# A change to a kernel

A Trainium2 kernel in raw Bass. Each change is traced through the code before it is run; then its result is given, and at the end why.

## The inputs

From the reference program:

~~~python
D_MODEL = 2048
BATCH = 1
SEQ = 512
DEPTH = 1
GRID_W = 64
CTX_LEN = 256
D_POOL = 1024
POOL_WINDOWS = (2, 4, 8, 16)
N_POOL_GROUPS = 4
POOL_GROUP = D_POOL // N_POOL_GROUPS
HG_HEADS = 8
HG_DK = 128
HG_DV = 128
HG_WIDTH = HG_HEADS * HG_DK
CHUNK = 64
N_BRANCH = 2
IN_COLS = D_POOL + 5 * HG_WIDTH + N_BRANCH * D_MODEL
N_EXPERTS = 16
N_EXPERT_GROUPS = 4
EXPERTS_PER_GROUP = N_EXPERTS // N_EXPERT_GROUPS
TOP_K = 2
D_EXPERT = 512
MOE_BLOCK = 128
EPS = 1e-6
kernel_name = 'hybrid_pool_hgrn2_moe_dit'
_drawn_inputs = setup_inputs
def setup_inputs(seed: int = 0) -> dict:
    key = jax.random.key(seed)
    ks = jax.random.split(key, 22)
    D = D_MODEL
    nrm = lambda k, shape, s: jax.random.normal(k, shape, jnp.float32) * s
    return {
        'x': nrm(ks[0], (BATCH, SEQ, D), 1.0),
        'c': nrm(ks[1], (BATCH, D), 1.0),
        'ctx': nrm(ks[2], (BATCH, CTX_LEN, D), 1.0),
        'c_ctx': nrm(ks[3], (D,), 1.0),
        'w_ada': nrm(ks[4], (DEPTH, D, 6 * D), 0.5 * D ** -0.5),
        'b_ada': nrm(ks[5], (DEPTH, 6 * D), 0.01),
        'norm1_w': 1.0 + nrm(ks[6], (DEPTH, D), 0.02),
        'norm2_w': 1.0 + nrm(ks[7], (DEPTH, D), 0.02),
        'w_in': nrm(ks[8], (DEPTH, D, IN_COLS), D ** -0.5),
        'w_pool_group': nrm(ks[9], (DEPTH, N_POOL_GROUPS, POOL_GROUP, POOL_GROUP), POOL_GROUP ** -0.5),
        'pool_scale': 1.0 + nrm(ks[10], (DEPTH, D_POOL), 0.02),
        'hg_norm_w': 1.0 + nrm(ks[11], (DEPTH, HG_WIDTH), 0.02),
        'lb_logits': nrm(ks[12], (2, DEPTH, HG_WIDTH), 0.1),
        'w_branch_pool': nrm(ks[13], (DEPTH, D_POOL, D), D_POOL ** -0.5),
        'w_branch_hgrn': nrm(ks[14], (DEPTH, HG_WIDTH, D), HG_WIDTH ** -0.5),
        'w_out': nrm(ks[15], (DEPTH, D, D), D ** -0.5),
        'w_router': nrm(ks[16], (D, N_EXPERTS), D ** -0.5),
        'router_bias': nrm(ks[17], (N_EXPERTS,), 0.01),
        'w_e1': nrm(ks[18], (DEPTH, N_EXPERTS, D, D_EXPERT), D ** -0.5),
        'w_e3': nrm(ks[19], (DEPTH, N_EXPERTS, D, D_EXPERT), D ** -0.5),
        'w_e2': nrm(ks[20], (DEPTH, N_EXPERTS, D_EXPERT, D), D_EXPERT ** -0.5),
        'final_norm_w': 1.0 + nrm(ks[21], (D,), 0.02),
    }
def setup_inputs(seed=0):
    import zlib
    import numpy as np
    out = dict(_drawn_inputs(seed))
    spreads = {}
    factors = {'ctx': 8.0,
     'c_ctx': 7.549,
     'b_ada': 3.031,
     'norm1_w': 3.857,
     'norm2_w': 2.689,
     'pool_scale': 7.662,
     'hg_norm_w': 4.297,
     'final_norm_w': 2.759}
    for name, (base, spread) in spreads.items():
        noise = np.random.default_rng([zlib.crc32(name.encode()), seed]).standard_normal(out[name].shape)
        drawn = base * np.exp(spread * noise) if base else spread * noise
        out[name] = jnp.asarray(drawn.astype(out[name].dtype))
    for name, factor in factors.items():
        out[name] = (out[name] * factor).astype(out[name].dtype)
    return out
~~~

## The kernel

This version passes the check below. Parts that the changes do not touch are left out, as marked.

~~~python
from contextlib import ExitStack
import numpy as np
import concourse.bass as bass
from concourse import mybir
F32 = mybir.dt.float32
F32R = mybir.dt.float32r
I32 = mybir.dt.int32
U8 = mybir.dt.uint8
ALU = mybir.AluOpType
ACT = mybir.ActivationFunctionType
AX = mybir.AxisListType
ds = bass.ds
P = 128
D = 2048
KT = D // P
SEQ = 512
CTX = 256
NTOK = SEQ // P
# ... lines 19 to 29 left out
E = 16
GROUPS = 4
DX = 512
BLK = 128
NXTRA = 7
NBLK = E + NXTRA
# ... lines 36 to 38 left out
EH = 6
EP = 6
# ... lines 41 to 47 left out
    def did(self, ins):
        ins.then_inc(self.sem, 1)
        self.k += 1
# ... lines 51 to 65 left out
    def new(self, name, shape, dtype):
        size = int(np.prod(shape[1:])) * {F32: 4, F32R: 4, I32: 4, U8: 1}[dtype]
        at = self.at
        self.at += (size + 31) // 32 * 32
        assert self.at <= self.end, f"{name} does not fit: {self.at - self.end} bytes over"
        return self.nc.alloc_sbuf_tensor_at(name, shape, dtype, offset=at)
# ... lines 72 to 80 left out
    last = eng.tensor_tensor(k[:, :, b, :], k[:, :, b, :],
                             t[:, :, a].unsqueeze(2).to_broadcast([P, n, half]), ALU.mult)
    if T_next is not None:
        chain.did(last)
        last = eng.tensor_tensor(T_next, t[:, :, 0], t[:, :, 1], ALU.mult)
    return last
def build(nc, x, c, ctx_tokens, c_ctx, w_ada, b_ada, norm1_w, norm2_w, w_in, w_pool_group, pool_scale,
# ... lines 88 to 104 left out
    h2_d = nc.dram_tensor("h2_rows", [SEQ, D], F32).ap()
    y_d = nc.dram_tensor("block_outputs", [NBLK * BLK, D], F32).ap()
    stack = ExitStack()
    with stack:
# ... lines 109 to 117 left out
        iota = small.new("iota", [P, P], F32)
# ... lines 119 to 174 left out
        S = [rb.new("S_f", [P, NCH, P], F32), rb.new("S_b", [P, NCH, P], F32)]
# ... lines 176 to 234 left out
        table_i = keep.new("table_i", [P, NBLK + 1], I32)
# ... lines 236 to 241 left out
        part_sq = keep.new("part_sq", [P, NTOK, 4], F32)
        rt_small = keep.new("rt_small", [P, 16, E], F32)
        tb = Room(nc, base, 30, 42)
        in_block = tb.new("in_block", [P, 2 * NTOK, NBLK + 1], F32)
# ... lines 246 to 251 stand in the diff
        act_room = Room(nc, base, 30, 42)
        act_sig = act_room.new("act_sig", [P, DX], F32)
        act_u = act_room.new("act_u", [P, DX], F32)
        act = act_room.new("act", [P, DX], F32)
        eh = Room(nc, base, 42, 90)
        e_hi = eh.new("e_hi", [P, EH, UNIT], F32R)
        e_lo = eh.new("e_lo", [P, EH, UNIT], F32R)
        ex = Room(nc, base, 10, 30)
        xe_hi = ex.new("xe_hi", [P, KT, BLK], F32R)
        xe_lo = ex.new("xe_lo", [P, KT, BLK], F32R)
        actT_hi = ex.new("actT_hi", [P, 4, BLK], F32R)
        actT_lo = ex.new("actT_lo", [P, 4, BLK], F32R)
        xe = Room(nc, base, 162, 170).new("xe", [P, D], F32)
# ... lines 265 to 282 left out
                    own.did(last)
            return last
        ps = psum("ps", [P, 8, 512])
        ZA, ZB, BF, BB, BD, TR, OB, UB = range(8)
# ... lines 287 to 292 stand in the diff
        vec_in = sem("vec_in")
        x_in = [sem(f"x_in{i}") for i in range(3)]
        ada_in = [sem(f"ada_in{i}") for i in range(4)]
        vec_T, vecT_rdy, cs_rdy = sem("vec_T"), sem("vecT_rdy"), sem("cs_rdy")
# ... lines 297 to 341 left out
        sel_rdy, pos_mm, onehot_rdy, tab_mm, table_rdy = (sem(s) for s in (
            "sel_rdy", "pos_mm", "onehot_rdy", "tab_mm", "table_rdy"))
        e_in = raw_in
        gate_mm, y0_in = sem("gate_mm"), [sem(f"y0_in{i}") for i in range(2)]
        e_hi_done, e_split, e_units = sem("e_hi_done"), sem("e_split"), sem("e_units")
        xe_in, xe_T, xe_hi_rdy, xe_rdy = (sem(s) for s in (
            "xe_in", "xe_T", "xe_hi_rdy", "xe_rdy"))
        sg_rdy, u_rdy, act_rdy, act_T, actT_hi_rdy, actT_rdy = (sem(s) for s in (
            "sg_rdy", "u_rdy", "act_rdy", "act_T", "actT_hi_rdy", "actT_rdy"))
# ... lines 351 to 371 left out
        def ctx_bank(h, i):
            if h >= EARLY:
                return ps[:, i, 0:CTX]
# ... lines 375 to 380 left out
        def _(sp):
            sp.dma_start(ident[:], consts[:, 0:P]).then_inc(consts_in, 16)
            sp.dma_start(upper[:], consts[:, P:2 * P]).then_inc(consts_in, 16)
            sp.dma_start(iota[:], consts[:, 2 * P:3 * P]).then_inc(consts_in, 16)
# ... lines 385 to 485 left out
            for n in range(8):
# ... lines 487 to 494 left out
                if n == 6:
                    sp.wait_ge(xe_in, 16)
# ... lines 497 to 502 left out
            sp.wait_ge(table_rdy, 1)
# ... lines 504 to 515 left out
        def _(pe):
            mm = pe.matmul
            pe.sem_inc(units_done, 2)
            pe.sem_inc(e_units, EH)
# ... lines 520 to 746 left out
            def ada_sum(j):
                pe.wait_ge(ada2_free, j * 4 + 6)
                pe.wait_ge(row_rdy, j + 1)
                mm(ps[0:1, UB, :], ones[:, 0:1], acc[:], start=True, stop=True).then_inc(row_mm, 1)
# ... lines 751 to 759 left out
            def turn_x2(cb, t):
# ... lines 761 to 766 left out
                for j in range(4):
                    last = pe.transpose(ps[:, 4 + t % 2, j * P:(j + 1) * P],
                                        x2[:, t, cb * 512 + j * P:cb * 512 + (j + 1) * P], ident[:])
                last.then_inc(x2_T, 1)
            def part_logits(cb):
                pe.wait_ge(x2T_rdy, X2T + cb * 4 + 4)
                pe.wait_ge(ws_rdy, cb + 1)
                for j in range(4):
                    last = mm(ps[32 * j:32 * j + 32, 6, :], w_scaled[:, j, :], x2T[:, j, :], start=(cb == 0),
# ... lines 776 to 818 left out
            for t in range(NTOK):
                last = mm(ps[:, 0, t * E:(t + 1) * E], osq[:, t * P:(t + 1) * P], group_sum[:], start=True, stop=True)
            last.then_inc(lg_step, 1)
            pe.wait_ge(col_rdy, COL_EXACT)
# ... lines 823 to 829 stand in the diff
            mm(counts, upper_r[:], chosen, start=True, stop=False, skip_group_check=True)
            for s in range(1, NTOK + 1):
                last = mm(counts[:, s * E:], ones_r[:], chosen[:, 0:(NTOK + 1 - s) * E], start=False,
                          stop=(s == NTOK), skip_group_check=True)
            last.then_inc(pos_mm, 1)
            keep_busy(24)
            pe.wait_ge(onehot_rdy, 1)
            for n in range(2 * NTOK):
                last = mm(ps[:, 3, 0:NBLK + 1], slot_1[:, n, :], block_tok_r[:, n, :], start=(n == 0),
# ... lines 839 to 841 left out
            for z in range(2):
                for n in range(2 * NTOK):
                    last = mm(ps[:, 2, 0:NBLK + 1], slot_1[:, n, :], block_gate[:, z, n, :],
                              start=(z == 0 and n == 0), stop=(z == 1 and n == 2 * NTOK - 1))
            last.then_inc(gate_mm, 1)
            keep_busy(12)
            def e_unit(g, slot, parts):
                pe.wait_ge(e_split, g + (2 * EP + 1))
# ... lines 850 to 854 left out
                last.then_inc(e_units, 1)
            def up_unit(g, slot, q, b):
                e_unit(g, slot, [(b, kk, xe_hi[:, 2 * q + kk, :], xe_lo[:, 2 * q + kk, :],
                                   2 * q + kk == 0, 2 * q + kk == KT - 1) for kk in range(2)])
            def down_unit(g, slot, q):
                k = q // 2
                e_unit(g, slot, [(2 + 2 * (q % 2) + n, n, actT_hi[:, k, :], actT_lo[:, k, :], k == 0, k == 3)
                                  for n in range(2)])
# ... lines 863 to 872 stand in the diff
                pe.wait_ge(act_rdy, b + 1)
                for j in range(4):
                    last = pe.transpose(ps[:, 6, j * P:(j + 1) * P],
                                        act[:].rearrange("t (p k) -> t k p", k=4)[:, j, :], ident[:])
                last.then_inc(act_T, 1)
            def x_ready(b):
# ... lines 879 to 894 stand in the diff
                    if q == 8:
                        pe.wait_ge(act_rdy, e)
                    if q == 16:
                        pe.wait_ge(actT_rdy, e + 2)
                        pe.wait_ge(y_ev, e * 4)
                    if q < 16:
                        up_unit(g, (q + 4) % EH, q % 8, q // 8)
                    else:
                        down_unit(g, (q + 4) % EH, q - 16)
                    if q == 2:
                        turn_act(e - 1)
                    if 17 <= q <= 20:
                        turn_x(e + 1, q - 17)
            x_ready(E)
            turn_act(E - 1)
            pe.wait_ge(actT_rdy, E + 2)
            pe.wait_ge(y_ev, 4 * E)
            for q in range(8):
                down_unit(E * 24 - 8 + q, (q + 4) % EH, q)
            n_extra = pe.value_load(route_i[0:1, 7:8], min_val=0, max_val=NXTRA)
            with pe.Fori(0, NXTRA) as b:
                with pe.If(b < n_extra):
                    for part in range(4):
                        turn_x(b + (E + 1), part)
                    x_ready(b + (E + 1))
                    pe.wait_ge(u_rdy, b + E)
                    pe.wait_ge(act_rdy, b + E)
                    for q in range(16):
                        up_unit(b * 24 + (E * 24 + q), q % EH, q % 8, q // 8)
                    turn_act(b + E)
                    pe.wait_ge(actT_rdy, b + (E + 3))
                    pe.wait_ge(y_ev, b * 4 + 4 * (E + 1))
                    for q in range(8):
                        down_unit(b * 24 + (E * 24 + 16 + q), (q + 4) % EH, q)
                pe.nop()
        @block.scalar
        def _(act_e):
# ... lines 932 to 940 left out
            for r in range(0, NTOK + NCTX, 3):
# ... lines 942 to 949 left out
                for n in range(r, r + 3):
                    act_e.wait_ge(x_T, n + 1)
                    for g in (0, 2):
                        dst = xT_ctx[:, 4 * g:4 * g + 4, n * P:(n + 1) * P] if n < NCTX else \
                            xT_lat[:, 4 * g:4 * g + 4, (n - NCTX) * P:(n - NCTX + 1) * P]
                        act_e.copy(dst, bank(g).rearrange("p (j t) -> p j t", j=4)).then_inc(xT_act, 1)
            def hi(s, slot, hslot, uses):
                act_e.wait_ge(raw_in[slot], uses)
                act_e.wait_ge(units_done, s + 1)
                act_e.copy(w_hi[:, hslot, :], raw[:, slot, :]).then_inc(hi_done, 1)
            def mod_out(g):
# ... lines 961 to 963 left out
                for q in range(2):
                    last = act_e.copy(mod01_row[32 * q:32 * q + 2, g, :], ps[32 * q:32 * q + 2, OB + g, :])
                last.then_inc(mod_rdy, 1)
            def ctx_hi(n):
                act_e.wait_ge(h_rdy, n + (1 if n < CTX_PIECES // 2 else 5))
                act_e.copy(hc_hi[:, 2 * n:2 * n + 2, :], xT_ctx[:, 2 * n:2 * n + 2, :]).then_inc(h_hi, 1)
# ... lines 970 to 981 left out
            def ctx_copies(hd):
                act_e.wait_ge(ctx_state, hd + 1)
                act_e.wait_ge(c_v_T, hd + 1)
                act_e.copy(c_v[:].rearrange("p t v -> p (t v)"), ps[:, OB, CTX:2 * CTX]).then_inc(c_v_rdy, 1)
                act_e.wait_ge(c_kg_T, hd + 1)
                act_e.copy(c_kgT[:].rearrange("p z t k -> p (z t k)"), bank(UB)).then_inc(c_kgT_rdy, 1)
            def hl_hi_piece(n):
                act_e.wait_ge(h_rdy, n + (CTX_PIECES // 2 + 1 if n < CTX_PIECES // 2 else CTX_PIECES + 1))
                act_e.copy(hl_hi[:, 2 * n:2 * n + 2, :], xT_lat[:, 2 * n:2 * n + 2, :]).then_inc(h_hi, 1)
            for s in range(N_EARLY, U_H):
# ... lines 992 to 996 left out
                if half:
# ... lines 998 to 1005 left out
                    if i == 2:
                        if h >= 2:
                            act_e.wait_ge(c_v_T, h - 1)
                        act_e.copy(c_vT[:, h % 2, :], ctx_bank(h, 2)).then_inc(c_v_ev, 1)
# ... lines 1010 to 1027 left out
            def lat_scan(h, main, lag):
                hd = h - 1
                for u in range(H_U if main else 9):
                    if main:
# ... lines 1032 to 1056 left out
                        if u == 7:
# ... lines 1058 to 1060 left out
                            act_e.copy(vT_sb[:], bank(ZB)).then_inc(v_ev, 1)
# ... lines 1062 to 1065 left out
                        if u == 10:
# ... lines 1067 to 1069 left out
                            act_e.copy(v_sb[:].rearrange("p t v -> p (t v)"), bank(TR)).then_inc(v_rdy, 1)
# ... lines 1071 to 1114 left out
            def pool_hi(n):
                act_e.wait_ge(pg_ev, 2 * n + 2)
                act_e.copy(poolT_hi[:, 2 * n:2 * n + 2, :], poolT[:, 2 * n:2 * n + 2, :]).then_inc(h_hi, 1)
            def hg_hi_piece(n):
                act_e.wait_ge(hgw_rdy, 2 * n + 2)
                act_e.copy(hg_hi[:, 2 * n:2 * n + 2, :], hg[:, 2 * n:2 * n + 2, :]).then_inc(h_hi, 1)
# ... lines 1121 to 1140 left out
            def merged_hi(n):
                act_e.wait_ge(m_in[n], M_BASE[n] + 16)
                act_e.copy(m_hi[:, 2 * n:2 * n + 2, :], m_sb[:, 2 * n:2 * n + 2, :]).then_inc(h_hi, 1)
            def square(cb, prev, t):
                act_e.wait_ge(x2_rdy, cb * 4 + (4 * prev + 4 + t + 1))
                own.wait()
                if isinstance(cb, int):
# ... lines 1148 to 1152 left out
            def x2T_copy(cb, prev, t):
                act_e.wait_ge(x2_T, cb * 4 + (X2_T + 4 * prev + t + 1))
                act_e.wait_ge(part_mm, cb + prev)
                act_e.copy(x2T[:, :, t * P:(t + 1) * P], bank(4 + t % 2).rearrange("p (j t) -> p j t", j=4)
# ... lines 1157 to 1190 left out
            act_e.copy(osq[:], bank(6)).then_inc(lg_step, 1)
            act_e.wait_ge(lg_step, LG_RDY)
            activate(rt[:, 0, :], rt[:, 3, :], ACT.Sigmoid).then_inc(lg_step, 1)
            def e_hi_unit(g, n, uses):
                slot = n // 2 % EP
                act_e.wait_ge(e_in[slot], uses + E_BASE[slot])
                act_e.wait_ge(e_units, g + 1)
# ... lines 1198 to 1204 stand in the diff
                activate(act_sig[:], bank(0), ACT.Sigmoid).then_inc(sg_rdy, 1)
            def act_hi(b):
                act_e.wait_ge(act_T, b + 1)
                act_e.copy(actT_hi[:].rearrange("p k t -> p (k t)"), bank(6)).then_inc(actT_hi_rdy, 1)
            def gate_of(b):
                return gate_tab[:, b:b + 1] if isinstance(b, int) else gate_tab[:, ds(b, 1)]
            def y_copy(b, units):
                act_e.wait_ge(e_units, units)
                act_e.wait_ge(y_out, b * 32 + 16 * NTOK)
                for part in range(4):
                    activate(y_sb[:, part * 512:(part + 1) * 512], bank(2 + part), ACT.Copy, scale=gate_of(b)
                             ).then_inc(y_ev, 1)
            AHEAD = EH - 1
            for q in range(AHEAD):
                e_hi_unit(q, q, 16 * (q // 2 // EP + 1))
            act_e.wait_ge(table_rdy, 1)
            for part in range(4):
# ... lines 1222 to 1237 stand in the diff
                    n = q + AHEAD
                    e_hi_unit(e * 24 + (n - 8), n + 4, e * 32 + 16 * ((n // 2 + 2) // EP))
                    if q == 3:
                        act_hi(e - 1)
                    if q == 9:
                        act_e.wait_ge(e_units, e * 24 + EH)
                        sig1(e)
                    if q == 17:
                        act_e.wait_ge(e_units, e * 24 + (EH + 8))
                    if 18 <= q <= 21:
                        x_hi(e + 1, q - 18)
                y_copy(e - 1, e * 24 + (EH + 16))
            act_hi(E - 1)
            for q in range(AHEAD, 8):
                e_hi_unit(E * 24 - 8 + q, q + 4, E * 32 + 16 * ((q // 2 + 2) // EP))
            y_copy(E - 1, E * 24 + EH)
            n_extra = act_e.value_load(route_i[0:1, 7:8], min_val=0, max_val=NXTRA)
            with act_e.Fori(0, NXTRA) as b:
                with act_e.If(b < n_extra):
                    for part in range(4):
                        x_hi(b + (E + 1), part)
                    for q in range(24):
                        e_hi_unit(b * 24 + (24 * E + q), q, b * 32 + 16 * (2 * E + q // 2 // EP + 1))
                        if q == 10:
                            act_e.wait_ge(e_units, b * 24 + (24 * E + EH + 8))
# ... lines 1263 to 1265 left out
                    y_copy(b + E, b * 24 + (E * 24 + EH + 24))
# ... lines 1267 to 1276 left out
        def _(dve):
            own = Chain(dve, v_own)
            tt, ts, stt = dve.tensor_tensor, dve.tensor_scalar, dve.scalar_tensor_tensor
            for s, n in ((ctx_state, 1), (hg_rdy, 1), (ph_rdy, 1), (m_rdy, 1), (row_rdy, 1), (ada2_free, 2),
                         (w_ev, 4), (x2_rdy, 4), (m4_rdy, 1), (e_split, 2 * EP), (xe_rdy, 2), (actT_rdy, 2)):
# ... lines 1282 to 1292 left out
            tt(lb_tmp[:, 0, :], lb, lb, ALU.subtract).then_inc(lb_in, 1)
# ... lines 1294 to 1300 left out
            own.did(tt(lbv[:, 0], prob, prob, ALU.subtract))
            own.wait()
            own.did(ts(lbv[:, 1], lbv[:, 0], -1.0, 1.0, ALU.mult, ALU.add))
            for r in range(0, NTOK + NCTX, 3):
                dve.wait_ge(ssq_rdy, r // 3 + 1)
                ts(stat[:, 1, r:r + 3], stat[:, 0, r:r + 3], 1.0 / D, EPS, ALU.mult, ALU.add).then_inc(var_rdy, 1)
# ... lines 1307 to 1309 left out
                for n in range(r, r + 3):
                    ts(x_tok[:, n % 3, :], x_tok[:, n % 3, :], stat[:, 3, n:n + 1], None, ALU.mult).then_inc(xn_rdy, 1)
# ... lines 1312 to 1346 left out
            def ctx_lo(n):
                dve.wait_ge(h_hi, n + 1)
                dst, hi_, src = (a[:, 2 * n:2 * n + 2, :] for a in (hc_lo, hc_hi, xT_ctx))
                tt(dst, src, hi_.bitcast(F32), ALU.subtract).then_inc(h_split, 1)
# ... lines 1351 to 1375 left out
            def hl_lo_piece(n):
                dve.wait_ge(h_hi, CTX_PIECES + n + 1)
                tt(hl_lo[:, 2 * n:2 * n + 2, :], xT_lat[:, 2 * n:2 * n + 2, :],
                   hl_hi[:, 2 * n:2 * n + 2, :].bitcast(F32), ALU.subtract).then_inc(h_split, 1)
            def ctx_keys(h):
# ... lines 1381 to 1388 left out
                ts(c_kg[:, h % 2, 0, :], c_f[:, 0, :], -1.0, 1.0, ALU.mult, ALU.add).then_inc(ff_taken, 1)
# ... lines 1390 to 1425 left out
            def select(hd, idx):
                dve.wait_ge(lv_mm, hd * 8 + (idx + 1))
                if idx == 0:
                    tt(A[:], bank(BD).rearrange("p (c t) -> p c t", c=NCH),
                       ident[:].unsqueeze(1).to_broadcast([P, NCH, P]), ALU.mult).then_inc(lv_sel, 1)
# ... lines 1431 to 1463 left out
            def weigh(hd):
                ts(hg[:, hd, :], hg[:, hd, :], vecT[:, V_HG + hd:V_HG + hd + 1], None, ALU.mult).then_inc(hgw_rdy, 1)
            def lat_scan(h, main, lag):
                hd = h - 1
                for u in range(H_U if main else 11):
# ... lines 1469 to 1472 left out
                    if main:
# ... lines 1474 to 1485 left out
                        if u == 2:
# ... lines 1487 to 1489 left out
                            ts(KG[0], f_sb[0][:], -1.0, 1.0, ALU.mult, ALU.add).then_inc(kf_rdy, 1)
# ... lines 1491 to 1514 left out
                    if lag:
# ... lines 1516 to 1521 left out
                        if u == 8:
                            dve.wait_ge(n_mm, hd + 1)
                            ts(osq[:], bank(UB), 1.0 / P, EPS, ALU.mult, ALU.add).then_inc(nv_rdy, 1)
# ... lines 1525 to 1572 left out
            def ada_row(j):
                dve.wait_ge(row_mm, j + 2)
                dve.wait_ge(b_in, j * 16 + 16)
                tt(mod_row[0:1, :], ps[0:1, UB, :], b_row[0:1, :], ALU.add).then_inc(row_rdy, 1)
            def merged_lo(n):
                dve.wait_ge(h_hi, M_PIECES + n + 1)
                tt(m_lo[:, 2 * n:2 * n + 2, :], m_sb[:, 2 * n:2 * n + 2, :],
                   m_hi[:, 2 * n:2 * n + 2, :].bitcast(F32), ALU.subtract).then_inc(h_split, 1)
# ... lines 1581 to 1611 left out
            def columns(cb):
                at = (lambda n: slice(cb * n, cb * n + n)) if isinstance(cb, int) else (lambda n: ds(cb * n, n))
# ... lines 1614 to 1617 left out
                tt(w_scaled[:, :, 0:E], w_r[:, at(4), :], m34_col[:, 0, at(4)].unsqueeze(2).to_broadcast([P, 4, E]),
                   ALU.mult).then_inc(ws_rdy, 1)
            def modulated(cb, prev):
                for t in range(NTOK):
                    if isinstance(cb, int):
# ... lines 1623 to 1628 left out
            def project(cb, first, last):
                for u in range(7 if last else 8):
# ... lines 1631 to 1638 left out
                    if u == 6:
                        if first:
# ... lines 1641 to 1643 left out
                            tt(m3_w[:], w_r[:].rearrange("p k e -> p e k"),
                               m34_col[:, 1, :].unsqueeze(1).to_broadcast([P, E, KT]), ALU.mult).then_inc(col_rdy, 1)
                            dve.wait_ge(col_rdy, COL_M3)
                            dve.tensor_reduce(m3_part[:], m3_w[:], AX.X, ALU.add).then_inc(col_rdy, 1)
                            dve.tensor_reduce(group_sum[:], ident[:].rearrange("p (g r) -> p r g", g=4)[:, 0:E, :],
                                              AX.X, ALU.add).then_inc(col_rdy, 1)
# ... lines 1650 to 1652 left out
                at = (lambda n: slice(cb * n, cb * n + n)) if isinstance(cb, int) else (lambda n: ds(cb * n, n))
# ... lines 1654 to 1673 left out
            R = lambda i: rt[:, i, :]
            R3 = lambda i: rt[:, i, :].rearrange("p (t e) -> p t e", e=E)
            R4 = lambda i: rt[:, i, :].rearrange("p (g a) -> p g a", a=4)
            SM = lambda i: rt_small[:, i, :]
            def step(ins):
                own.did(ins)
# ... lines 1680 to 1685 stand in the diff
            own.did(dve.tensor_copy(chosen_r[:, NTOK, :], SM(15)))
            dve.tensor_copy(upper_r[:], upper[:]).then_inc(col_rdy, 1)
            dve.wait_ge(sq_done, 16)
            own.did(dve.tensor_reduce(stat2[:, 0, :], part_sq[:], AX.X, ALU.add))
            own.wait()
            ts(stat2[:, 1, :], stat2[:, 0, :], 1.0 / D, EPS, ALU.mult, ALU.add).then_inc(var_rdy, 1)
# ... lines 1692 to 1700 left out
            step(tt(R3(3), ps[:, 0, 0:NTOK * E].rearrange("p (t e) -> p t e", e=E),
                    stat2[:, 3, :].unsqueeze(2).to_broadcast([P, NTOK, E]), ALU.mult))
            dve.wait_ge(m3_step, 2)
            tt(R3(3), R3(3), m3_logit[:].unsqueeze(1).to_broadcast([P, NTOK, E]), ALU.add).then_inc(lg_step, 1)
            def e_lo_unit(g, n):
# ... lines 1706 to 1731 stand in the diff
            step(stt(out=R4(9), in0=R4(2), scalar=0.0, in1=of_group, op0=ALU.is_equal, op1=ALU.mult))
            step(stt(out=R4(10), in0=R4(2), scalar=1.0, in1=of_group, op0=ALU.is_equal, op1=ALU.mult))
            tt(chosen_r[:, 0:NTOK, :], R3(9), R3(10), ALU.add).then_inc(sel_rdy, 1)
            for z in range(2):
                step(tt(R(4 + z), R(0), R(9 + z), ALU.mult))
                step(dve.tensor_reduce(gate_w[:, z, :], R3(4 + z), AX.X, ALU.add))
            step(tt(SM(4)[:, 0:NTOK], gate_w[:, 0, :], gate_w[:, 1, :], ALU.add))
            step(dve.reciprocal(SM(4)[:, 4:4 + NTOK], SM(4)[:, 0:NTOK]))
            for z in range(2):
                step(tt(gate_w[:, z, :], gate_w[:, z, :], SM(4)[:, 4:4 + NTOK], ALU.mult))
# ... lines 1742 to 1744 left out
            step(dve.tensor_copy(SM(5), ps[:, 1, NTOK * E:(NTOK + 1) * E]))
            step(ts(SM(6), SM(5), float(BLK), None, ALU.is_gt))
            step(stt(out=SM(7), in0=SM(5), scalar=2.0 * BLK, in1=SM(6), op0=ALU.is_gt, op1=ALU.add))
            step(stt(out=SM(6), in0=SM(5), scalar=3.0 * BLK, in1=SM(7), op0=ALU.is_gt, op1=ALU.add))
            step(dve.tensor_tensor_scan(SM(8), ones[:, 0:E], SM(6), 0.0, ALU.mult, ALU.add))
            step(tt(SM(9), SM(8), SM(6), ALU.subtract))
            step(ts(SM(9), SM(9), E - 1.0, float(BLK), ALU.add, ALU.mult))
            step(stt(out=SM(10), in0=iota_e, scalar=float(BLK), in1=SM(9), op0=ALU.mult, op1=ALU.subtract))
            step(dve.tensor_copy(R(4), ps[:, 1, 0:NTOK * E]))
            over_t = lambda a: a.unsqueeze(1).to_broadcast([P, NTOK, E])
            step(stt(out=R3(5), in0=R3(4), scalar=float(BLK), in1=over_t(SM(10)), op0=ALU.is_lt, op1=ALU.mult))
            step(tt(R(5), R(5), R(4), ALU.add))
            step(tt(R3(5), R3(5), over_t(SM(9)), ALU.add))
            for z in range(2):
                step(tt(R(6 + z), R(5), R(9 + z), ALU.mult))
                step(dve.tensor_reduce(SM(11)[:, 4 * z:4 * z + NTOK], R3(6 + z), AX.X, ALU.add))
            own.did(dve.tensor_copy(dest_i[:].rearrange("p z t -> p (z t)"), SM(11)[:, 0:2 * NTOK]))
            starts24 = rt[:, 13, 0:NBLK + 1]
            step(ts(starts24, iota[:, 0:NBLK + 1], float(BLK), None, ALU.mult))
            n2 = 2 * NTOK
            step(tt(in_block[:], SM(11)[:, 0:n2].unsqueeze(2).to_broadcast([P, n2, NBLK + 1]),
                    starts24.unsqueeze(1).to_broadcast([P, n2, NBLK + 1]), ALU.is_ge))
            step(dve.tensor_reduce(SM(14)[:, 0:n2], in_block[:], AX.X, ALU.add))
            step(ts(SM(14)[:, 0:n2], SM(14)[:, 0:n2], -float(BLK), float(BLK), ALU.mult, ALU.add))
            step(tt(SM(14)[:, 0:n2], SM(14)[:, 0:n2], SM(11)[:, 0:n2], ALU.add))
            step(tt(block_tok[:], in_block[:, :, 0:NBLK], in_block[:, :, 1:NBLK + 1], ALU.subtract))
            for z in range(2):
                b_z = block_tok[:, NTOK * z:NTOK * z + NTOK, :]
                own.did(tt(block_tok_r[:, NTOK * z:NTOK * z + NTOK, 0:NBLK], b_z,
                           tok_ids[:].unsqueeze(2).to_broadcast([P, NTOK, NBLK]), ALU.mult))
            own.did(dve.tensor_copy(block_tok_r[:, :, NBLK:NBLK + 1], SM(15)[:, 0:2 * NTOK].unsqueeze(2)))
            own.wait()
            tt(slot_1[:], SM(14)[:, 0:n2].unsqueeze(2).to_broadcast([P, n2, P]),
               iota[:].unsqueeze(1).to_broadcast([P, n2, P]), ALU.is_equal).then_inc(onehot_rdy, 1)
            later = rt[:, 11:13, :].rearrange("p a b -> p (a b)")[:, 0:NXTRA * E].rearrange("p (b e) -> p b e", e=E)
            step(tt(later, SM(8).unsqueeze(1).to_broadcast([P, NXTRA, E]),
                    iota_e[:, 0:NXTRA].unsqueeze(2).to_broadcast([P, NXTRA, E]), ALU.is_le))
            step(dve.tensor_reduce(SM(12)[:, 0:NXTRA], later, AX.X, ALU.add))
            step(ts(SM(12)[:, 0:NXTRA], SM(12)[:, 0:NXTRA], E - 1.0, None, ALU.min))
            step(dve.tensor_copy(SM(12)[:, NXTRA:NXTRA + 1], SM(8)[:, E - 1:E]))
            step(dve.tensor_copy(route_i[:], SM(12)[:, 0:8]))
            step(dve.memset(table_i[:], 0))
            e_lo_unit(0, 0)
            dve.wait_ge(tab_mm, 1)
            dve.tensor_copy(table_i[:, 0:NBLK], ps[:, 3, 0:NBLK]).then_inc(table_rdy, 1)
            own.did(dve.tensor_copy(gate_hi[:], gate_w[:]))
            own.wait()
            own.did(tt(gate_lo[:], gate_w[:], gate_hi[:].bitcast(F32), ALU.subtract))
            own.wait()
            own.did(dve.tensor_copy(block_gate[:, :, :, NBLK], SM(15)[:, 0:4 * NTOK].rearrange("p (z n) -> p z n", z=2)))
            for z, part in enumerate((gate_hi, gate_lo)):
                last = tt(block_gate[:, z, :, 0:NBLK], block_tok[:], part[:].bitcast(F32).rearrange("p z t -> p (z t)")
                          .unsqueeze(2).to_broadcast([P, 2 * NTOK, NBLK]), ALU.mult)
                if z == 0:
                    own.did(last)
            own.wait()
# ... lines 1801 to 1807 stand in the diff
                dve.wait_ge(sg_rdy, b + 1)
                if not first:
                    dve.wait_ge(act_rdy, b)
                tt(act_u[:], bank(0), act_sig[:], ALU.mult).then_inc(u_rdy, 1)
            def gate_up(b, units, first=False):
                dve.wait_ge(e_units, units)
# ... lines 1814 to 1817 left out
            def act_lo(b):
                dve.wait_ge(actT_hi_rdy, b + 1)
                tt(actT_lo[:].rearrange("p k t -> p (k t)"), bank(6),
                   actT_hi[:].rearrange("p k t -> p (k t)").bitcast(F32), ALU.subtract).then_inc(actT_rdy, 1)
            AHEAD = EH - 1
            for q in range(1, AHEAD):
                e_lo_unit(q, q)
            dve.wait_ge(gate_mm, 2)
            dve.tensor_copy(gate_tab[:], ps[:, 2, 0:NBLK + 1]).then_inc(table_rdy, 1)
            for part in range(4):
# ... lines 1828 to 1842 stand in the diff
                    e_lo_unit(e * 24 + (n - 8), n + 4)
                    if q == 3:
                        act_lo(e - 1)
                    if q == 9:
                        silu(e)
                    if q == 17:
                        gate_up(e, e * 24 + (EH + 8))
                    if 18 <= q <= 21:
                        x_lo(e + 1, q - 18)
            act_lo(E - 1)
            for q in range(AHEAD, 8):
                e_lo_unit(E * 24 - 8 + q, q + 4)
            n_extra = dve.value_load(route_i[0:1, 7:8], min_val=0, max_val=NXTRA)
            with dve.Fori(0, NXTRA) as b:
                with dve.If(b < n_extra):
                    for part in range(4):
                        x_lo(b + (E + 1), part)
                    for q in range(24):
                        e_lo_unit(b * 24 + (24 * E + q), q)
                        if q == 10:
                            silu(b + E)
                        if q == 16:
                            gate_up(b + E, b * 24 + (24 * E + EH + 16))
                            act_lo(b + E)
                dve.nop()
            def finish(i):
                o = o_sb[:, i, :]
                dve.wait_ge(ssq_rdy, 2 + i + 1)
                ts(stat2[:, 1, i:i + 1], stat2[:, 0, i:i + 1], 1.0 / D, EPS, ALU.mult, ALU.add).then_inc(var_rdy, 1)
# ... lines 1872 to 1890 left out
        def _(pool):
            own = Chain(pool, p_own)
            tt, ts = pool.tensor_tensor, pool.tensor_scalar
# ... lines 1894 to 1898 left out
            def ctx_keys(h):
# ... lines 1900 to 1907 left out
                own.did(ts(c_f[:, 1, :], c_sig[:, 1 + h % 2, :], lb_p[:, 3:4], lb_p[:, 2:3], ALU.mult, ALU.add))
                own.wait()
                own.pass_waits()
                ts(c_kg[:, h % 2, 1, :], c_f[:, 1, :], -1.0, 1.0, ALU.mult, ALU.add).then_inc(fb_taken, 1)
# ... lines 1912 to 1920 left out
            pool.dma_start(y_d[E * BLK:, :].rearrange("(p r) (s n) -> p (r s) n", p=P, n=512),
                           osq[:].unsqueeze(1).to_broadcast([P, NXTRA * D // 512, 512])).then_inc(row_out, 16)
# ... lines 1923 to 1945 left out
            def lat_scan(h, lag):
# ... lines 1947 to 1958 left out
                ts(KG[1], f_sb[1][:], -1.0, 1.0, ALU.mult, ALU.add).then_inc(kb_rdy, 1)
# ... lines 1960 to 2032 left out
            h2_rows = h2_d.rearrange("(t p) d -> t p d", p=P)
# ... lines 2034 to 2038 left out
            pool.wait_ge(table_rdy, 1)
            def gather(b, column):
                own.wait()
                own.did(pool.tensor_copy(idx_now[:], table_i[:, ds(column, 1)]))
                own.wait()
                own.pass_waits()
                pool.indirect_dma_start(out=xe[:], out_offset=None, in_=h2_d,
                                        in_offset=bass.IndirectOffsetOnAxis(ap=idx_now[:, 0:1], axis=0)
                                        ).then_inc(xe_in, 16)
            def store(b):
                for n in range(2):
# ... lines 2050 to 2061 stand in the diff
                pool.wait_ge(xe_T, e * 4 + 4)
                gather(e + 1, e + 1)
                store(e - 1)
                own.end(E - 1)
            pool.wait_ge(xe_in, 16 * (E + 1))
            n_extra = pool.value_load(route_i[0:1, 7:8], min_val=0, max_val=NXTRA)
            store(E - 1)
            with pool.Fori(0, NXTRA) as b:
                with pool.If(b < n_extra):
                    own.loop(b, 2)
                    pool.wait_ge(xe_T, b * 4 + 4 * (E + 1))
                    gather(b + (E + 1), b + E)
                    pool.wait_ge(xe_in, b * 16 + 16 * (E + 2))
# ... lines 2075 to 2079 left out
            def gather_y(z, i, dst, add=ALU.bypass):
                return pool.indirect_dma_start(out=dst[:, i, :], out_offset=None, in_=y_d,
                                               in_offset=bass.IndirectOffsetOnAxis(ap=dest_i[:, z, i:i + 1], axis=0),
# ... lines 2083 to 2133 left out
~~~

## The check

Each version is built for the chip and then run in the instruction-level simulator with its race detector on. The run must end, and the outputs must be finite and agree with the reference within bounds. A version can fail by a data race, a semaphore race, a deadlock, NaN or inf, wrong values, a read of memory that it has not written, or a refusal by the build. The simulator fills memory that was never written with NaN and refuses most reads of bytes that still belong to an earlier tile.

## Change 1, to the kernel above

~~~diff
--- before.py
+++ after.py
@@ -246,6 +246,8 @@
         block_tok = tb.new("block_tok", [P, 2 * NTOK, NBLK], F32)
         block_tok_r = tb.new("block_tok_r", [P, 2 * NTOK, NBLK + 1], F32R)
         block_gate = tb.new("block_gate", [P, 2, 2 * NTOK, NBLK + 1], F32R)
+        pairs = tb.new("pairs", [P, 2, 16 * NTOK * GROUPS], F32)
+        earlier = tb.new("earlier", [P, 4, 4], F32)
         slot_1 = tb.new("slot_1", [P, 2 * NTOK, P], F32R)
         e_raw = [Room(nc, base, at, at + 8).new(f"e_raw{i}", [P, 2, UNIT], F32)
                  for i, at in enumerate((98, 106, 146, 90, 154, 186))]
@@ -287,6 +289,10 @@
         def halves(pair, first, width, half):
             return bass.AP(pair.tensor, first, [[2 * SEQ, P], [2 * half, width // (2 * half)], [SEQ + half, 2],
                                                 [1, half]])
+        def x_bank(b, part):
+            if isinstance(b, int) and b <= 1:
+                return ((6, 7, 2, 3), (4, 5, 2, 3))[b][part]
+            return 6 + part % 2
         def bank(b, n=512):
             return ps[:, b, 0:n]
         consts_in = sem("consts_in")
@@ -823,7 +829,7 @@
             def keep_busy(n):
                 for _ in range(n):
                     mm(bank(UB), upper_r[:], m_hi[:, 8, :], start=True, stop=True)
-            keep_busy(28)
+            keep_busy(20)
             pe.wait_ge(sel_rdy, 1)
             counts = ps[:, 1, 0:(NTOK + 1) * E]
             chosen = chosen_r[:].rearrange("p t e -> p (t e)")
@@ -863,10 +869,14 @@
             def turn_x(b, part):
                 if part == 0:
                     pe.wait_ge(xe_in, b * 16 + 16)
-                pe.wait_ge(xe_rdy, b * 4 + (part + 1))
-                pe.wait_ge(actT_rdy, b + 1)
+                if isinstance(b, int) and b == 1:
+                    if part == 2:
+                        pe.wait_ge(xe_rdy, 6)
+                elif not isinstance(b, int) or b:
+                    pe.wait_ge(xe_rdy, b * 4 + (part + 1))
+                    pe.wait_ge(actT_rdy, b + 1)
                 for j in range(4):
-                    last = pe.transpose(ps[:, 6 + part % 2, j * P:(j + 1) * P],
+                    last = pe.transpose(ps[:, x_bank(b, part), j * P:(j + 1) * P],
                                         xe[:].rearrange("t (p k) -> t k p", k=KT)[:, 4 * part + j, :], ident[:])
                 last.then_inc(xe_T, 1)
             def turn_act(b):
@@ -879,16 +889,16 @@
                 pe.wait_ge(xe_rdy, b * 4 + 6)
             for part in range(4):
                 turn_x(0, part)
-            x_ready(0)
             for q in range(16):
+                if q < 8 and q % 2 == 0:
+                    pe.wait_ge(xe_rdy, q // 2 + 3)
                 up_unit(q, q % EH, q % 8, q // 8)
-            for part in range(4):
-                if part == 0:
-                    pe.wait_ge(e_units, EH + 16)
-                turn_x(1, part)
+                if 6 <= q <= 9:
+                    turn_x(1, q - 6)
             with pe.Fori(1, E) as e:
-                x_ready(e)
                 for q in range(24):
+                    if q < 8 and q % 2 == 0:
+                        pe.wait_ge(xe_rdy, e * 4 + (q // 2 + 3))
                     g = e * 24 + (q - 8)
                     if q == 0:
                         pe.wait_ge(u_rdy, e)
@@ -1198,7 +1208,7 @@
                 act_e.copy(e_hi[:, n % EH, :], e_raw[slot][:, n % 2, :]).then_inc(e_hi_done, 1)
             def x_hi(b, part):
                 act_e.wait_ge(xe_T, b * 4 + (part + 1))
-                act_e.copy(xe_hi[:, 4 * part:4 * part + 4, :].rearrange("p k t -> p (k t)"), bank(6 + part % 2)
+                act_e.copy(xe_hi[:, 4 * part:4 * part + 4, :].rearrange("p k t -> p (k t)"), bank(x_bank(b, part))
                            ).then_inc(xe_hi_rdy, 1)
             def sig1(b):
                 act_e.wait_ge(u_rdy, b)
@@ -1222,16 +1232,14 @@
                 x_hi(0, part)
             for q in range(16):
                 n = q + AHEAD
-                if n < 16:
-                    e_hi_unit(n, n, 16 * (n // 2 // EP + 1))
+                e_hi_unit(n, n, 16 * (n // 2 // EP + 1))
                 if q == 8:
                     act_e.wait_ge(e_units, EH + 8)
                     activate(act_sig[:], bank(0), ACT.Sigmoid).then_inc(sg_rdy, 1)
-            act_e.wait_ge(e_units, EH + 16)
-            for part in range(4):
-                x_hi(1, part)
-            for n in range(AHEAD):
-                e_hi_unit(16 + n, 16 + n, 16 * ((16 + n) // 2 // EP + 1))
+                if q in (10, 12, 14, 15):
+                    part = (10, 12, 14, 15).index(q)
+                    act_e.wait_ge(e_units, EH + (10 + 2 * part))
+                    x_hi(1, part)
             act_e.wait_ge(table_rdy, 2)
             with act_e.Fori(1, E) as e:
                 for q in range(24):
@@ -1680,6 +1688,8 @@
                 own.wait()
             modulated(3, 0)
             dve.wait_ge(units_done, 2 + S_W + 32)
+            own.did(tt(earlier[:], iota[:, 0:4].unsqueeze(1).to_broadcast([P, 4, 4]),
+                       iota[:, 0:4].unsqueeze(2).to_broadcast([P, 4, 4]), ALU.is_gt))
             own.did(dve.tensor_copy(ones_r[:], ones[:]))
             own.did(dve.memset(SM(15), 0.0))
             own.wait()
@@ -1706,26 +1716,24 @@
                 dve.wait_ge(e_hi_done, g + 1)
                 tt(e_lo[:, n % EH, :], e_raw[n // 2 % EP][:, n % 2, :], e_hi[:, n % EH, :].bitcast(F32), ALU.subtract
                    ).then_inc(e_split, 1)
-            def rank(value, out, scratch, width):
-                v, o, s = (a.rearrange("p (g a) -> p g a", a=4) for a in (value, out, scratch))
+            def rank(value, out, width):
                 n = width // 4
-                step(dve.memset(out, 0.0))
-                for b in range(4):
-                    if b < 3:
-                        r = s[:, :, b + 1:4]
-                        step(tt(r, v[:, :, b:b + 1].to_broadcast([P, n, 3 - b]), v[:, :, b + 1:4], ALU.is_ge))
-                        step(tt(o[:, :, b + 1:4], o[:, :, b + 1:4], r, ALU.add))
-                    if b > 0:
-                        r = s[:, :, 0:b]
-                        step(tt(r, v[:, :, b:b + 1].to_broadcast([P, n, b]), v[:, :, 0:b], ALU.is_gt))
-                        step(tt(o[:, :, 0:b], o[:, :, 0:b], r, ALU.add))
+                v, o = (t.rearrange("p (g a) -> p g a", a=4) for t in (value, out))
+                over, net = (pairs[:, i, 0:16 * n].rearrange("p (g a b) -> p g a b", a=4, b=4) for i in range(2))
+                step(tt(over, v.unsqueeze(3).to_broadcast([P, n, 4, 4]), v.unsqueeze(2).to_broadcast([P, n, 4, 4]),
+                        ALU.is_ge))
+                step(tt(over, over, earlier[:].unsqueeze(1).to_broadcast([P, n, 4, 4]), ALU.mult))
+                step(tt(net, over.rearrange("p g a b -> p g b a"), over, ALU.subtract))
+                step(dve.tensor_reduce(o, net, AX.X, ALU.add))
+                step(tt(o, o, iota[:, 0:4].unsqueeze(1).to_broadcast([P, n, 4]), ALU.subtract))
+                step(ts(out, out, 3.0, None, ALU.add))
             normed(1)
             dve.wait_ge(lg_step, LG_SCORE)
             step(tt(R3(1), R3(0), bias_row[:].unsqueeze(1).to_broadcast([P, NTOK, E]), ALU.add))
-            rank(R(1), R(2), R(3), NTOK * E)
+            rank(R(1), R(2), NTOK * E)
             step(stt(out=R(4), in0=R(2), scalar=2.0, in1=R(1), op0=ALU.is_lt, op1=ALU.mult))
             step(dve.tensor_reduce(SM(0), R4(4), AX.X, ALU.add))
-            rank(SM(0), SM(1), SM(2), NTOK * GROUPS)
+            rank(SM(0), SM(1), NTOK * GROUPS)
             win_g = SM(3)
             step(ts(win_g, SM(1), 0.0, None, ALU.is_equal))
             of_group = win_g.unsqueeze(2).to_broadcast([P, NTOK * GROUPS, 4])
@@ -1801,7 +1809,7 @@
             last.then_inc(gate_mm, 1)
             def x_lo(b, part):
                 dve.wait_ge(xe_hi_rdy, b * 4 + (part + 1))
-                tt(xe_lo[:, 4 * part:4 * part + 4, :].rearrange("p k t -> p (k t)"), bank(6 + part % 2),
+                tt(xe_lo[:, 4 * part:4 * part + 4, :].rearrange("p k t -> p (k t)"), bank(x_bank(b, part)),
                    xe_hi[:, 4 * part:4 * part + 4, :].rearrange("p k t -> p (k t)").bitcast(F32), ALU.subtract
                    ).then_inc(xe_rdy, 1)
             def silu(b, first=False):
@@ -1828,15 +1836,12 @@
                 x_lo(0, part)
             for q in range(16):
                 n = q + AHEAD
-                if n < 16:
-                    e_lo_unit(n, n)
+                e_lo_unit(n, n)
                 if q == 8:
                     silu(0, True)
+                if q in (10, 12, 14, 15):
+                    x_lo(1, (10, 12, 14, 15).index(q))
             gate_up(0, EH + 16, True)
-            for part in range(4):
-                x_lo(1, part)
-            for n in range(AHEAD):
-                e_lo_unit(16 + n, 16 + n)
             with dve.Fori(1, E) as e:
                 for q in range(24):
                     n = q + AHEAD
@@ -2050,12 +2055,16 @@
                     cols = slice(n * D // 2, (n + 1) * D // 2)
                     pool.wait_ge(y_ev, b * 4 + (6 + 2 * n))
                     pool.dma_start(y_d[ds(b * BLK, BLK), cols], y_sb[:, cols]).then_inc(y_out, 16)
-            gather(0, 0)
+            def gather_now(column):
+                pool.indirect_dma_start(out=xe[:], out_offset=None, in_=h2_d,
+                                        in_offset=bass.IndirectOffsetOnAxis(ap=table_i[:, column:column + 1], axis=0)
+                                        ).then_inc(xe_in, 16)
+            gather_now(0)
+            pool.wait_ge(xe_in, 16)
+            pool.wait_ge(xe_T, 4)
+            gather_now(1)
             pool.dma_start(m5_row[:], mod_d[0, 3 * D:4 * D].partition_broadcast(P)).then_inc(rows_in, 16)
             pool.dma_start(fn_row[:], final_norm_w.partition_broadcast(P)).then_inc(rows_in, 16)
-            pool.wait_ge(xe_in, 16)
-            pool.wait_ge(xe_T, 4)
-            gather(1, 1)
             with pool.Fori(1, E) as e:
                 own.loop(e - 1, 2)
                 pool.wait_ge(xe_in, e * 16 + 16)
~~~

### Trace

1. Hunks in order.
- Allocation: `pairs` and `earlier` enter room `tb` (30 to 42 KiB), so `slot_1` shifts.
- `x_bank`: block 0 turns use banks 6, 7, 2, 3; block 1 uses 4, 5, 2, 3; later blocks keep 6 and 7.
- PE: `keep_busy(28)` becomes 20.
- `turn_x`: no `xe_rdy`/`actT_rdy` wait for block 0, one `xe_rdy` 6 wait for block 1.
- PE main: `x_ready(0)` and `x_ready(e)` become per-part waits; `turn_x(1, ...)` moves into q = 6..9.
- ScalarE: `x_hi` uses `x_bank`; `e_hi_unit` runs to n = 20, with `x_hi(1, ...)` at q = 10, 12, 14, 15.
- VectorE: `earlier` is written, `rank` is rewritten, `x_lo` uses `x_bank`, and its loop is interleaved like ScalarE's.
- Pool: `gather_now` reads `table_i` columns directly; the row loads move after gather 1.

2. Room `tb`. NTOK = 4, NBLK = 23. Bytes: in_block 768, block_tok 736, block_tok_r 768, block_gate 1536, pairs 2·256·4 = 2048, earlier 64, slot_1 4096. The sum is 10016 of 12288, so it fits. `pairs[:, i, 0:16 * n]` needs 256 floats at n = 16 and 64 at n = 4, both inside.

3. Is `earlier` written over live bytes, or read too soon? Its write follows `dve.wait_ge(units_done, 2 + S_W + 32)`. The former owner of 30 to 42 KiB is in left-out lines, so no finding rests on it. `own.did` counts the write, and the `own.wait()` after `SM(15)` covers it before `rank`.

4. Does the new `rank` compute the old rank? `earlier[a][b]` is iota[b] > iota[a], so 1 for b > a. `over[a][b]` is (v_a >= v_b) for b > a. The reduction of `over^T - over` over b gives the count of b < a with v_b >= v_a, minus the count of b > a with v_a >= v_b. Subtracting a and adding 3 turns the second term into the count of b > a with v_b > v_a, because 3 - a elements lie above. That equals the old rule, ties included. All operands are SBUF fp32, three free dimensions each, and each instruction goes through `step`. Closed.

5. Counts for block 0. `xe_rdy` starts at 2. Part p is ready at p + 3. `up_unit` q uses chunks 2q and 2q+1, thus part q // 2, and the wait is `q // 2 + 3`: 3, 4, 5, 6 at q = 0, 2, 4, 6. In the loop e = 1 gives 7, 8, 9, 10, and x(1) raises `xe_rdy` from 6 to 10. e = 15 gives 63 to 66, right for 2 + 4·16. Closed.

6. May `x_hi(1, p)` overwrite `xe_hi` while PE reads it? The second pass reads part p in units 8 + 2p and 9 + 2p. `e_units` starts at EH, so unit 9 + 2p done means EH + 10 + 2p, exactly the new wait. `x_lo` follows through `xe_hi_rdy`. Closed.

7. Can the interleaving deadlock? `e_hi_unit(20)` waits `e_units` 21, which is unit 14 done. `x_hi(1,3)` at q = 15 then waits EH + 16 = 22, unit 15, whose weights were split earlier. PE at q = 6 waits `xe_in` 32, fed by gather 1, which waits only `xe_T` 4. At q = 8 PE waits `xe_rdy` 6, already met by its own q = 6 wait. The loop starts at g = 24 + 5 - 8 = 21, next after 20. No cycle appears.

8. Pool. `gather_now(0)` follows `pool.wait_ge(table_rdy, 1)`, after the copy into `table_i`. Gather 1 waits `xe_in` 16 and `xe_T` 4, so the `xe` bytes are free. The two dropped `own.did` calls shift the chain base before `own.loop(e - 1, 2)`; the Chain body is left out, and nothing printed breaks on that.

9. Banks of block 1. Parts 0 and 1 use banks 4 and 5, which no printed later reader holds. Parts 2 and 3 reuse banks 2 and 3 behind `xe_rdy` 6, when every `x_lo(0, ...)` has read them. `down_unit` in trip 1 writes banks 2 to 5 only after PE waited `xe_rdy` 10. `turn_act` uses bank 6, last read by `x_lo(0,0)`. Closed.

10. Banks of block 0. Bank 7 was last written by `keep_busy(12)` on PE itself. Bank 3 held the token table: `dve.tensor_copy(table_i[:, 0:NBLK], ps[:, 3, 0:NBLK]).then_inc(table_rdy, 1)`, then Pool waits `table_rdy` 1, gathers, and PE waits `xe_in` 16. Bank 3 is ordered.

11. Bank 2 held the gate table. PE writes `ps[:, 2, 0:NBLK + 1]` and ends with `last.then_inc(gate_mm, 1)`, taking it to 2. VectorE then runs `e_lo_unit` 1 to 4, `dve.wait_ge(gate_mm, 2)`, and `dve.tensor_copy(gate_tab[:], ps[:, 2, 0:NBLK + 1]).then_inc(table_rdy, 1)`. Is that read ordered before `turn_x(0, 2)`, which now transposes into bank 2?

12. PE after `gate_mm`: `keep_busy(12)` has no wait; definitions follow; then `turn_x(0, 0)` waits `xe_in` 16, and parts 1, 2, 3 wait for nothing because b is the int 0. The only wait is `xe_in` 16. Its producer, gather 0, depends on `table_rdy` 1, incremented before VectorE even starts on `gate_hi` and `block_gate`. The gate copy raises `table_rdy` to 2, which only ScalarE is shown awaiting.

13. Could another edge cover it? The first `e_split` wait sits in `e_unit`, after all four turns. The waits on `xe_rdy` 3 and up also come after them. The old code had `pe.wait_ge(xe_rdy, part + 1)`: at part 2 that was 3, met only by `x_lo(0, 0)`, which VectorE issues after the gate copy; moreover the old target was bank 6. Both protections are gone.

14. So VectorE's read of bank 2, partitions 0 to 127, and PE's write of `ps[:, 2, 0:512]` are unordered. The Trainium skill's page on PSUM says two engines on the same bank and quadrant at once collide, and the hardware does not arbitrate. Timing (a 1 MiB gather against four subtractions) may often put the copy first, but no semaphore states it. A late copy would also load transposed x as gates.

15. Weighing: the arithmetic, space, counts and progress all close. The remaining fault is the missing order between the gate-table read and `turn_x(0, 2)`. It exists on every schedule as an absent edge, whereas wrong gates would need a particular schedule. The forecast is a data race reported on PSUM bank 2.

Verdict before the run: it fails with a data race (chance of passing: 12 in 100).

### Result

The version failed with a data race.

~~~text
PsumBankConflict: PSUM bank conflict (core 0): PE WRITE(ps) and the earlier DVE READ(ps) both use PSUM bank 2, partitions 0-31, and nothing orders them: the earlier instruction is DVE instruction #1390 and engine PE is only synchronized with DVE instructions through #1385.
Prior Instruction I-9065 : DVE TensorCopy wait:S[gate_mm]>=2 out=[dt.float32@gate_tab_154_set:[[24, 128], [1, 24]]] in=[dt.float32@ps_set+1024:[[4096, 128], [1, 24]]]  update:S[table_rdy]++1
Current Instruction I-5092 :  PE Matmult out=[dt.float32@ps_set+1024:[[4096, 128], [1, 128]]] in=[dt.float32@ident_49_set:[[128, 128], [1, 128]], dt.float32@xe_183_set+8:[[2048, 128], [16, 128]]] start_tensor_calc=True stop_tensor_calc=True is_transpose=True tile_size=(128, 128) tile_position=(0, 0) 
~~~

## Trying a fix

Steps 11 to 14 found this. DVE #1390, the `gate_tab` copy behind `gate_mm` 2, reads bank 2; PE's I-5092 is `turn_x(0, 2)`, synchronized only through #1385. PE needs the copy's own increment, `table_rdy` 2, before part 2.

~~~diff
--- before.py
+++ after.py
@@ -889,4 +889,6 @@
                 pe.wait_ge(xe_rdy, b * 4 + 6)
             for part in range(4):
+                if part == 2:
+                    pe.wait_ge(table_rdy, 2)
                 turn_x(0, part)
             for q in range(16):
~~~

Count 2 of `table_rdy` is raised only by the gate copy, after count 1 on the same engine, so the transposes into bank 2 follow the read. The copy needs `gate_mm` 2, already issued by PE, and five weight units that the initial `e_units` of EH admits, so no cycle forms. Bank 3 is ordered through `xe_in`. The remaining risk is a fault hidden in the interleaved block 1 or in left-out lines. Chance of passing: 88 in 100.

The patched version passed the check.

The run confirms that the wait orders the pair, and the check passes; the patched version was not run on a chip. It cures the fault. "PE needs the copy's own increment" is too strong: `xe_rdy` 3, raised by `x_lo(0, 0)` after the copy, would order part 2 as well, with one more dependence. Parts 0 and 1 keep their freedom; parts 2 and 3 give up only their chance to precede the copy.

## Why change 1 failed

A turn into a PSUM bank has to follow the last read of that bank by another engine. The rule comes from the message and from the Trainium skill's PSUM page. Before the change, part 2 went to bank 6 and its `xe_rdy` wait also placed it after the gate copy. A run on a chip could go wrong: overlap raises an error with wrong data read, and a late copy would take transposed x as gates (not run).

The trace in hindsight. The forecast was right, and steps 11 to 13 decided it. Step 4 is false in "three free dimensions each": the last `tt` on `o` has [P, n, 4], two, and `ts(out, out, ...)` has one. Step 7 is false in "waits only `xe_T` 4": gather 1 also follows `pool.wait_ge(xe_in, 16)`, as step 8 says. Steps 3 and 8 left doubts to unprinted lines (the former owner of the room, the Chain body); the patched version has both unchanged and passed, so for the simulator these close. The run showed no second fault.

To carry over. When a change moves a matmul or transpose output to another PSUM bank or drops its waits, find the last reader of that bank on another engine and check that a remaining wait counts that reader's own increment or one ordered after it, not an earlier increment of the same semaphore.
